# A change to a kernel

A Trainium2 kernel in Tile. Each change is traced through the code before it is run; then its result is given, and at the end why.

## The inputs

From the reference program:

~~~python
D_MODEL = 1024
BATCH = 1
SEQ = 512
DEPTH = 1
F_WIDTH = D_MODEL
F_GROUPS = 4
F_GROUP_DIM = F_WIDTH // F_GROUPS
M_WIDTH = 2 * D_MODEL
M_HEADS = 4
M_HEAD_DIM = M_WIDTH // M_HEADS
QKV_BLOCK = 4
CONV_K = 5
CHUNK = 128
N_BRANCHES = 2
EPS = 1e-6
IN_COLS = 2 * F_WIDTH + 3 * M_WIDTH + N_BRANCHES * D_MODEL
kernel_name = "hybrid_fnet_mlstm_gated_block"
_drawn_inputs = setup_inputs
def setup_inputs(seed: int = 0) -> dict:
    key = jax.random.key(seed)
    ks = jax.random.split(key, 24)
    def nrm(k, shape, scale):
        return jax.random.normal(k, shape, jnp.float32) * scale
    gate_in = 3 * M_WIDTH
    f_bias = jnp.broadcast_to(jnp.linspace(3.0, 6.0, M_HEADS, dtype=jnp.float32), (DEPTH, M_HEADS))
    nb = M_WIDTH // QKV_BLOCK
    return {
        "x": nrm(ks[0], (BATCH, SEQ, D_MODEL), 1.0),
        "norm_w": 1.0 + nrm(ks[1], (DEPTH, D_MODEL), 0.02),
        "w_in": nrm(ks[2], (DEPTH, D_MODEL, IN_COLS), D_MODEL ** -0.5),
        "w_fourier": nrm(ks[3], (DEPTH, F_WIDTH, D_MODEL), F_WIDTH ** -0.5),
        "conv_w": nrm(ks[4], (DEPTH, CONV_K, M_WIDTH), CONV_K ** -0.5),
        "conv_b": nrm(ks[5], (DEPTH, M_WIDTH), 0.02),
        "w_q": nrm(ks[6], (DEPTH, nb, QKV_BLOCK, QKV_BLOCK), QKV_BLOCK ** -0.5),
        "w_k": nrm(ks[7], (DEPTH, nb, QKV_BLOCK, QKV_BLOCK), QKV_BLOCK ** -0.5),
        "w_v": nrm(ks[8], (DEPTH, nb, QKV_BLOCK, QKV_BLOCK), QKV_BLOCK ** -0.5),
        "w_igate_fwd": nrm(ks[9], (DEPTH, gate_in, M_HEADS), 0.1 * gate_in ** -0.5),
        "b_igate_fwd": nrm(ks[10], (DEPTH, M_HEADS), 0.1),
        "w_fgate_fwd": nrm(ks[11], (DEPTH, gate_in, M_HEADS), 0.1 * gate_in ** -0.5),
        "b_fgate_fwd": f_bias + nrm(ks[12], (DEPTH, M_HEADS), 0.01),
        "w_igate_bwd": nrm(ks[13], (DEPTH, gate_in, M_HEADS), 0.1 * gate_in ** -0.5),
        "b_igate_bwd": nrm(ks[14], (DEPTH, M_HEADS), 0.1),
        "w_fgate_bwd": nrm(ks[15], (DEPTH, gate_in, M_HEADS), 0.1 * gate_in ** -0.5),
        "b_fgate_bwd": f_bias + nrm(ks[16], (DEPTH, M_HEADS), 0.01),
        "hnorm_w": 1.0 + nrm(ks[17], (DEPTH, M_WIDTH), 0.02),
        "skip_w": 1.0 + nrm(ks[18], (DEPTH, M_WIDTH), 0.02),
        "w_mlstm": nrm(ks[19], (DEPTH, M_WIDTH, D_MODEL), M_WIDTH ** -0.5),
        "w_out": nrm(ks[20], (DEPTH, D_MODEL, D_MODEL), D_MODEL ** -0.5),
        "final_norm_w": 1.0 + nrm(ks[21], (D_MODEL,), 0.02),
    }
def setup_inputs(seed=0):
    import zlib
    import numpy as np
    out = dict(_drawn_inputs(seed))
    spreads = {}
    factors = {'norm_w': 3.095,
     'conv_b': 3.349,
     'w_igate_fwd': 3.915,
     'b_igate_fwd': 64.0,
     'w_fgate_fwd': 8.0,
     'w_igate_bwd': 3.878,
     'b_igate_bwd': 26.019,
     'w_fgate_bwd': 8.0,
     'hnorm_w': 53.285,
     'skip_w': 25.273,
     'final_norm_w': 7.58}
    for name, (base, spread) in spreads.items():
        noise = np.random.default_rng([zlib.crc32(name.encode()), seed]).standard_normal(out[name].shape)
        drawn = base * np.exp(spread * noise) if base else spread * noise
        out[name] = __import__('jax').numpy.asarray(drawn.astype(out[name].dtype))
    for name, factor in factors.items():
        out[name] = (out[name] * factor).astype(out[name].dtype)
    return out
~~~

## The kernel

This version passes the check below.

~~~python
from contextlib import ExitStack
import concourse.bass as bass
import concourse.tile as tile
from concourse import mybir
from concourse._compat import with_exitstack
F32 = mybir.dt.float32
F32R = mybir.dt.float32r
AF = mybir.ActivationFunctionType
ALU = mybir.AluOpType
AX = mybir.AxisListType
S = 512
D = 1024
P = 128
NH = 4
EPS = 1e-6
NRAW = 3
NWARM = 12
XO = (4, 5, 6, 7, 8, 9, 10, 11, 12, 13, 14, 15, 0, 1, 2, 3)
NU0 = 3
SSQ_AT, RB_AT = (2, 2), (3, 2)
LOAD_AT, FOLD_AT, CONV_AT, DRAIN_AT = 1, 9, 5, 8
Z_FIRST = 3
V_NW, V_CB, V_CW, V_HN, V_SK = 0, 8, 24, 104, 120
V_WQ, V_WV, V_WK, V_WKR, V_END = 136, 200, 264, 328, 584
C_ID, C_MASK, C_BSEL, C_SEL, C_END = 0, 128, 160, 168, 296
F_CC, F_ST, F_ROW, F_END = 0, 514, 1026, 1155
@with_exitstack
def hybrid_block(ctx: ExitStack, tc, xT, xn, units, vecs, gates, gbias, consts, dft, fnw, out):
    nc = tc.nc
    te, ve, se, gp = nc.tensor, nc.vector, nc.scalar, nc.gpsimd
    top = ctx.enter_context(tc.tile_pool(name="top", bufs=1))
    ps = ctx.enter_context(tc.tile_pool(name="ps", bufs=4, space=bass.MemoryType.PSUM))
    count = [0]
    def tl(tag, shape, dtype=F32, bufs=1):
        count[0] += 1
        return top.tile(shape, dtype, tag=tag, name=f"{tag}_{count[0]}", bufs=bufs)
    def bank(tag, cols=512, rows=P):
        count[0] += 1
        return ps.tile([rows, cols], F32, tag=tag, name=f"{tag}_{count[0]}", bufs=4)
    def t2k(dtype=F32, cols=S):
        return tl("t2k", [P, cols], dtype, bufs=3)
    def hi_of(dst, src, scale=1.0):
        se.activation(dst, src, AF.Copy, scale=scale)
    def lo_of(dst, src, hi):
        ve.tensor_tensor(out=dst, in0=src, in1=hi.bitcast(F32), op=ALU.subtract)
    def pin(ins, on=True):
        return tc.keep_in_program_order(ins) if on else ins
    def mm3(acc, wh, wl, xh, xl, start, stop, pinned=False):
        pin(te.matmul(acc, wh, xh, start=start, stop=False), pinned)
        te.matmul(acc, wh, xl, start=False, stop=False)
        te.matmul(acc, wl, xh, start=False, stop=stop)
    nunits = units.shape[0]
    raws, split = {}, {}
    state = {"raw": 0, "split": 0, "next": 0}
    def fetch():
        i = state["raw"]
        if i < nunits:
            raws[i] = tl("raw", [P, 1024], bufs=NRAW)
            nc.sync.dma_start(raws[i], units[i])
            state["raw"] += 1
    def raw_unit(i):
        while state["raw"] <= i:
            fetch()
        return raws.pop(i)
    def prepare():
        i = state["split"]
        if i < nunits - 8:
            r = raw_unit(i)
            hi = tl("whi", [P, 1024], F32R, bufs=2)
            lo = tl("wlo", [P, 1024], F32R, bufs=2)
            hi_of(hi, r)
            lo_of(lo, r, hi)
            split[i] = (hi, lo)
            state["split"] += 1
            fetch()
    def unit():
        i = state["next"]
        while state["split"] < min(i + 2, nunits - 8):
            prepare()
        state["next"] += 1
        return split.pop(i)
    ones = tl("ones", [P, P])
    gp.memset(ones, 1.0)
    mhalf = tl("mhalf", [P, 1])
    gp.memset(mhalf, -0.5)
    warm = tl("warm", [P, 1])
    se.activation(warm, mhalf, AF.Silu)
    junk = bank("wk")
    for n in range(NWARM):
        te.matmul(junk[:, 0:P], ones, ones, start=True, stop=True)
    vc = tl("vecs", [P, V_WKR])
    def col(o):
        return vc[:, o : o + 1]
    xt = [tl(f"{('vhi', 'vlo')[k // 4]}{k % 4}", [P, S]) for k in range(8)]
    nc.sync.dma_start(vc[:, 0:8], vecs[:, 0:8])
    x_hi = [tl(f"hhi{k}", [P, 2, S], F32R) for k in range(4)]
    x_lo = [tl(f"hlo{k}", [P, 2, S], F32R) for k in range(4)]
    def hv(t, k):
        return t[k // 2][:, k % 2, :]
    def load_x(k):
        nc.sync.dma_start(xt[k], xT[k])
        hi_of(hv(x_hi, k), xt[k], scale=col(V_NW + k))
        ve.scalar_tensor_tensor(out=hv(x_lo, k), in0=xt[k], scalar=col(V_NW + k), in1=hv(x_hi, k).bitcast(F32),
                                op0=ALU.mult, op1=ALU.subtract)
    def load_part(i, n):
        if n == 0:
            raws[i] = tl("raw", [P, 1024], bufs=NRAW)
            if i < 2:
                split[i] = (tl("whi", [P, 1024], F32R, bufs=2), tl("wlo", [P, 1024], F32R, bufs=2))
            else:
                split[i] = (tl("so0", [P, 1024], F32R), tl("so1", [P, 1024], F32R))
        hs = slice(n * S, (n + 1) * S)
        nc.sync.dma_start(raws[i][:, hs], units[i][:, hs])
        hi_of(split[i][0][:, hs], raws[i][:, hs])
        lo_of(split[i][1][:, hs], raws[i][:, hs], split[i][0][:, hs])
    state["raw"] = state["split"] = NU0
    for k in range(8):
        load_x(k)
        if k % 4 == 0:
            for i in range(NU0):
                load_part(i, k // 4)
    for i in range(NU0):
        raws.pop(i)
    nc.sync.dma_start(vc[:, 8:V_WKR], vecs[:, 8:V_WKR])
    wkr = tl("a_col", [P, 16, 4, 4])
    nc.sync.dma_start(wkr, vecs[:, V_WKR:V_END].rearrange("p (i c d) -> p i c d", i=16, c=4))
    ident_c = tl("consts", [P, C_END])
    nc.sync.dma_start(ident_c, consts)
    ident = ident_c[:, C_ID : C_ID + P]
    mask = ident_c[:, C_MASK : C_MASK + 32]
    for n in range(2):
        fetch()
    def wview(name):
        return vc[:, name : name + 64].rearrange("p (i d) -> p i d", i=16)
    sqs = []
    for g in range(2):
        part = []
        for k in range(4):
            sq = tl(f"{('sa', 'sb')[g]}{k}", [P, S])
            se.activation(sq, xt[4 * g + k], AF.Square)
            part.append(sq)
        for k in range(1, 4):
            ve.tensor_tensor(out=part[0], in0=part[0], in1=part[k], op=ALU.add)
        sqs.append(part[0])
    w_gate = [tl(f"wf{j}", [P, 16, 32], F32R) for j in range(2)]
    m4 = tl("m4", [P, 16, 4])
    prod = tl("em_r", [P, 16, 4, 4])
    ve.tensor_tensor(out=prod, in0=wkr, in1=wview(V_WQ).unsqueeze(2).to_broadcast([P, 16, 4, 4]), op=ALU.mult)
    ve.tensor_reduce(out=m4, in_=prod, axis=AX.X, op=ALU.add)
    ve.tensor_scalar(out=m4, in0=m4, scalar1=float(512.0 ** -0.5), scalar2=None, op0=ALU.mult)
    grep, folded = {}, []
    def load_gates():
        for n, t in enumerate(("sa1", "sa2", "sa3", "sb1", "sb2", "sb3")):
            j, half = n // 2, n % 2
            grep[j, half] = tl(t, [P, 8, 16, 4])
            src = gates[:, j, 8 * half : 8 * half + 8].rearrange("p i (g d) -> p i g d", d=4)
            pin(nc.sync.dma_start(grep[j, half], src))
    def fold_gates():
        folded.append(True)
        folds = [tl("sa0", [P, 2, 16, 16]), tl("sb0", [P, 1, 16, 16])]
        for j, off in enumerate((V_WQ, V_WK, V_WV)):
            dst = folds[j // 2][:, j % 2]
            for half in range(2):
                hs = slice(8 * half, 8 * half + 8)
                g = grep[j, half]
                w = wview(off)[:, hs].unsqueeze(2).to_broadcast([P, 8, 16, 4])
                pin(gp.tensor_tensor(out=g, in0=g, in1=w, op=ALU.mult))
                ve.tensor_reduce(out=dst[:, hs, :], in_=g, axis=AX.X, op=ALU.add)
        f = folds[0]
        ve.tensor_tensor(out=f[:, 0], in0=f[:, 0], in1=f[:, 1], op=ALU.add)
        for j in range(2):
            src = folds[j][:, 0]
            se.activation(w_gate[j][:, :, 0:16], src, AF.Copy)
            ve.tensor_tensor(out=w_gate[j][:, :, 16:32], in0=src, in1=w_gate[j][:, :, 0:16].bitcast(F32), op=ALU.subtract)
    gate_ps = bank("wk", rows=32)
    pending = []
    xm, xc = {}, {}
    def gate_mm(item, last):
        p, i, ops = item
        n = 0
        for j, (h, l) in enumerate(ops):
            for r in (h, l):
                te.matmul(gate_ps, w_gate[j][:, i, :], r, start=p == 0 and n == 0, stop=last and n == 3)
                n += 1
    rb = tl("rb", [P, S])
    rc = tl("rc", [P, 4])
    def norm_rows():
        ssq = bank("wk", cols=4)
        for b in range(4):
            for g in range(2):
                te.matmul(ssq[:, b : b + 1], sqs[g][:, b * P : (b + 1) * P], ones[:, 0:1], start=g == 0, stop=g == 1)
        ve.tensor_scalar(out=rc, in0=ssq, scalar1=1.0 / D, scalar2=EPS, op0=ALU.mult, op1=ALU.add)
        gp.tensor_tensor(out=rc, in0=rc, in1=mhalf[:, 0:1].to_broadcast([P, 4]), op=ALU.pow)
    def norm_bcast():
        diag = tl("sa15", [P, 4, P])
        ve.tensor_tensor(out=diag, in0=ident.unsqueeze(1).to_broadcast([P, 4, P]),
                         in1=rc.unsqueeze(2).to_broadcast([P, 4, P]), op=ALU.mult)
        rbp = bank("wk")
        te.matmul(rbp, ones, diag.rearrange("p b c -> p (b c)"), start=True, stop=True)
        se.activation(rb, rbp, AF.Copy)
    slots = ["plo", "so", "phi", "vhi", "vlo"]
    kept = []
    def conv(i):
        p = len(xc)
        while pending and pending[0][0] <= (p - 5 if p < 12 else p - 4):
            if not folded:
                fold_gates()
            gate_mm(pending.pop(0), False)
        src = xm[i]
        cv = t2k()
        cw = [col(V_CW + 5 * i + k) for k in range(5)]
        se.activation(cv, src, AF.Identity, scale=cw[2], bias=col(V_CB + i))
        for k, o, s in ((0, slice(2, 512), slice(0, 510)), (1, slice(1, 512), slice(0, 511)),
                        (3, slice(0, 511), slice(1, 512)), (4, slice(0, 510), slice(2, 512))):
            ve.scalar_tensor_tensor(out=cv[:, o], in0=src[:, s], scalar=cw[k], in1=cv[:, o], op0=ALU.mult, op1=ALU.add)
        if p >= 12:
            xmh, xml, xch, xcl = (tl(f"{t}{i}", [P, S], F32R) for t in ("vhi", "vlo", "phi", "plo"))
            kept.append((xch, xcl))
        elif p % 5 == 1:
            pr = [tl(f"so{n}", [P, 2, S], F32R) for n in range(2)]
            xmh, xml, xch, xcl = pr[0][:, 0, :], pr[0][:, 1, :], pr[1][:, 0, :], pr[1][:, 1, :]
        else:
            xmh, xml, xch, xcl = (tl(f"{slots[p % 5]}{n}", [P, S], F32R) for n in range(4))
        hi_of(xmh, src)
        lo_of(xml, src, xmh)
        xc[i] = tl(f"sb{i}", [P, S])
        se.activation(xc[i], cv, AF.Silu)
        hi_of(xch, xc[i])
        lo_of(xcl, xc[i], xch)
        pending.append((p, i, ((xch, xcl), (xmh, xml))))
    def proj(hooks={}):
        wh, wl = unit()
        acc = bank("acc")
        for k in range(8):
            if k in hooks:
                hooks[k]()
            ks = slice(k * P, (k + 1) * P)
            mm3(acc, wh[:, ks], wl[:, ks], hv(x_hi, k), hv(x_lo, k), k == 0, k == 7, k in hooks)
        return acc
    def evac(dst, acc, func=None):
        ve.tensor_tensor(out=dst, in0=acc, in1=rb, op=ALU.mult)
        if func:
            se.activation(dst, dst, func)
    sz = []
    def new_sz():
        z2 = [tl(f"sz{n}", [P, 2, S]) for n in range(2)]
        sz.extend(z2[n // 2][:, n % 2, :] for n in range(4))
    def z_unit(d):
        if not sz:
            new_sz()
        evac(sz[d], proj(), AF.Silu)
    ready, waiting = [], []
    for n, (kind, i) in enumerate([("z", 0)] + [("x", i) for i in XO]):
        hooks = {}
        for (at, k), fn in ((SSQ_AT, norm_rows), (RB_AT, norm_bcast)):
            if at == n:
                hooks[k] = fn
        acc = proj(hooks)
        if kind == "z":
            new_sz()
            waiting.append((None, sz[i], acc, AF.Silu))
        else:
            xm[i] = tl(f"sa{i}", [P, S])
            waiting.append((i, xm[i], acc, None))
        if n >= RB_AT[0]:
            for j, *args in waiting:
                evac(*args)
                if j is not None:
                    ready.append(j)
            waiting.clear()
        if n == LOAD_AT:
            load_gates()
        if n == FOLD_AT and not folded:
            fold_gates()
        if n >= CONV_AT and ready:
            conv(ready.pop(0))
        while n >= DRAIN_AT and ready:
            conv(ready.pop(0))
        while folded and len(pending) > (1 if n < DRAIN_AT else 2):
            gate_mm(pending.pop(0), False)
    for d in range(1, Z_FIRST):
        z_unit(d)
    while pending:
        item = pending.pop(0)
        gate_mm(item, not pending)
    a_col = tl("a_col", [P, 4, 64])
    em_r = tl("em_r", [P, S], F32R)
    mx_r = tl("mx_r", [P, S], F32R)
    bsel = tl("bsel", [P, 8], F32R)
    def gate_chain():
        gb = tl("gb", [64, 2])
        nc.sync.dma_start(gb, gbias)
        graw = t2k()
        se.activation(graw[0:32, :], gate_ps, AF.Copy)
        spare = [tl(t, [64, 2, S]) for t in ("so0", "so1")]
        s0, s1, s2, s3 = spare[0][:, 0, :], spare[0][:, 1, :], spare[1][:, 0, :], spare[1][:, 1, :]
        s4, s5 = tl("wf2", [64, S]), tl("wf3", [64, S])
        ig, z, e, u, w = s0, s1, s2, s3, s4
        for j, t in enumerate((ig, z)):
            sp = bank("acc", rows=64)
            te.matmul(sp, ident_c[0:32, C_SEL + 64 * j : C_SEL + 64 * j + 64], graw[0:32, :], start=True, stop=True)
            se.activation(t[0:32, :], sp[0:32, :], AF.Identity, bias=gb[0:32, j : j + 1])
            se.activation(t[32:64, ::-1], sp[32:64, :], AF.Identity, bias=gb[32:64, j : j + 1])
        se.activation(e, z, AF.Abs)
        se.activation(e, e, AF.Exp, scale=-1.0)
        ve.tensor_scalar(out=u, in0=e, scalar1=1.0, scalar2=None, op0=ALU.add)
        ve.scalar_tensor_tensor(out=w, in0=u, scalar=-1.0, in1=e, op0=ALU.add, op1=ALU.subtract)
        se.activation(u, u, AF.Ln)
        ve.scalar_tensor_tensor(out=w, in0=z, scalar=0.0, in1=w, op0=ALU.min, op1=ALU.add)
        ve.tensor_tensor(out=w, in0=w, in1=u, op=ALU.subtract)
        fc = e
        ve.tensor_tensor_scan(out=fc, data0=ones[0:64, 0:1].to_broadcast([64, S]), data1=w, initial=0.0,
                              op0=ALU.mult, op1=ALU.add)
        a, mx = u, z
        ve.tensor_tensor(out=a, in0=ig, in1=fc, op=ALU.subtract)
        ve.tensor_tensor_scan(out=mx, data0=a, data1=a, initial=0.0, op0=ALU.max, op1=ALU.max)
        ve.tensor_tensor(out=fc, in0=fc, in1=mx, op=ALU.add)
        an, mxn, mn = s5, s0, s4
        for dst, srct in ((an, a), (mxn, mx), (mn, fc)):
            ve.tensor_copy(dst[0:32, :], srct[0:32, :])
            ve.tensor_copy(dst[32:64, ::-1], srct[32:64, :])
        for dst, srct in ((mx_r, mxn), (em_r, mn)):
            se.activation(dst[0:64, :], srct, AF.Copy)
            ve.tensor_tensor(out=dst[64:128, :], in0=srct, in1=dst[0:64, :].bitcast(F32), op=ALU.subtract)
        se.activation(bsel, ident_c[:, C_BSEL : C_BSEL + 8], AF.Copy)
        return an
    def gate_cols(an):
        tp = bank("acc", cols=256)
        for b in range(4):
            te.transpose(tp[:, b * 64 : (b + 1) * 64], an[:, b * P : (b + 1) * P], ident[0:64, 0:64])
        ve.tensor_copy(a_col.rearrange("p b r -> p (b r)"), tp)
    half = tl("half", [P, 2, 2])
    gp.memset(half, 0.0)
    for dr in range(2):
        gp.memset(half[:, dr, dr : dr + 1], 1.0)
    half_r = tl("half_r", [P, 2, P], F32R)
    se.activation(half_r.rearrange("p r (j m) -> p r j m", j=2), half.unsqueeze(3).to_broadcast([P, 2, 2, 64]), AF.Copy)
    u_hi, u_lo = {}, {}
    rows = gate_chain()
    for h in range(NH):
        c0 = 4 * h
        mb = tl("t2k", [P, 4, 32, 4], bufs=3)
        mh = tl("mhi", [P, 4, P], F32R)
        ml = tl("mlo", [P, 4, P], F32R)
        mk = mask.unsqueeze(1).unsqueeze(3).to_broadcast([P, 4, 32, 4])
        ve.tensor_tensor(out=mb, in0=m4[:, c0 : c0 + 4, :].unsqueeze(2).to_broadcast([P, 4, 32, 4]), in1=mk, op=ALU.mult)
        mbf = mb.rearrange("p i n c -> p i (n c)")
        hi_of(mh, mbf)
        lo_of(ml, mbf, mh)
        xh, xl, qh, ql = [], [], [], []
        for d in range(4):
            if h == 0:
                xh.append(kept[d][0])
                xl.append(kept[d][1])
                continue
            a_, b_ = tl(f"phi{d}", [P, S], F32R), tl(f"plo{d}", [P, S], F32R)
            hi_of(a_, xc[c0 + d])
            lo_of(b_, xc[c0 + d], a_)
            xh.append(a_)
            xl.append(b_)
        for d in range(4):
            acc = bank("wk")
            mm3(acc, mh[:, d, :], ml[:, d, :], xh[d], xl[d], True, True)
            a_, b_ = tl(f"vhi{d}", [P, S], F32R), tl(f"vlo{d}", [P, S], F32R)
            hi_of(a_, acc)
            lo_of(b_, acc, a_)
            qh.append(a_)
            ql.append(b_)
        vb = tl("mhi", [P, 4, 32, 4])
        gp.tensor_tensor(out=vb, in0=wview(V_WV)[:, c0 : c0 + 4, :].unsqueeze(2).to_broadcast([P, 4, 32, 4]), in1=mk, op=ALU.mult)
        vbf = vb.rearrange("p i n c -> p i (n c)")
        def decay():
            ws = [tl(f"wf{b}", [P, 640]) for b in range(4)]
            for dr in range(2):
                bc = bank("acc")
                te.matmul(bc, bsel[:, 4 * dr + h : 4 * dr + h + 1].to_broadcast([P, P]), mx_r, start=True, stop=True)
                for b in range(4):
                    n = (b + 1) * P
                    o, s = (slice(n, 640), slice(b * P, S)) if dr == 0 else (slice(0, n), slice(0, n))
                    r = 32 * dr + h
                    se.activation(ws[b][:, o], bc[:, s], AF.Exp, scale=-1.0, bias=a_col[:, b, r : r + 1])
            for b in range(4):
                n = (b + 1) * P
                blk = ws[b][:, n : n + P]
                gp.affine_select(out=blk, in_=blk, compare_op=ALU.is_ge, fill=0.0, base=0,
                                 pattern=[[1, P]], channel_multiplier=-1)
                blk = ws[b][:, n - P : n]
                gp.affine_select(out=blk, in_=blk, compare_op=ALU.is_ge, fill=0.0, base=0,
                                 pattern=[[-1, P]], channel_multiplier=1)
            return ws
        if h > 0:
            ws = decay()
        sps = []
        for b in range(4):
            sp = bank("wk")
            bs = slice(b * P, (b + 1) * P)
            for d in range(4):
                mm3(sp, xh[d][:, bs], xl[d][:, bs], qh[d], ql[d], d == 0, d == 3)
            sps.append(sp)
        if h > 0:
            sz.clear()
        else:
            for d in range(Z_FIRST, 4):
                z_unit(d)
            gate_cols(rows)
            ws = decay()
        ops = [bank("acc") for _ in range(4)]
        def o_unit(n):
            wh, wl = unit()
            for k2 in range(2):
                k = 2 * n + k2
                for t in range(4):
                    ts = slice(t * P, (t + 1) * P)
                    ks = slice(k2 * S, (k2 + 1) * S)
                    te.matmul(ops[t], hv(x_hi, k)[:, ts], wh[:, ks], start=k == 0, stop=False)
                    te.matmul(ops[t], hv(x_hi, k)[:, ts], wl[:, ks], start=False, stop=False)
                    te.matmul(ops[t], hv(x_lo, k)[:, ts], wh[:, ks], start=False, stop=k == 7)
        o_unit(0)
        so2 = [tl(f"so{n}", [P, 2, S]) for n in range(2)]
        so = [so2[t // 2][:, t % 2, :] for t in range(4)]
        def o_gate():
            for t in range(4):
                se.activation(so[t], ops[t], AF.Sigmoid, scale=rc[:, t : t + 1])
        for b in range(4):
            n = (b + 1) * P
            ve.tensor_tensor(out=ws[b][:, 0:n], in0=sps[b][:, 0:n], in1=ws[b][:, 0:n], op=ALU.mult)
            ve.tensor_tensor(out=ws[b][:, n:640], in0=sps[b][:, n - P : S], in1=ws[b][:, n:640], op=ALU.mult)
        sf, sb_ = t2k(), t2k()
        for acc, first, rest, off in ((sf, 0, (1, 2, 3), P), (sb_, 3, (2, 1, 0), 0)):
            for b in rest:
                n = (b + 1) * P
                rng = slice(n - P, S) if off else slice(0, n)
                wr = slice(n, 640) if off else slice(0, n)
                if b == rest[0]:
                    full = slice(P, 640) if off else slice(0, S)
                    keep = slice(0, P) if off else slice(n, S)
                    keepw = slice(P, 2 * P) if off else slice(n, S)
                    ve.tensor_copy(acc[:, keep], ws[first][:, keepw])
                    fr = slice(2 * P, 640) if off else slice(0, n)
                    ve.tensor_tensor(out=acc[:, rng], in0=ws[first][:, fr], in1=ws[b][:, wr], op=ALU.add)
                else:
                    ve.tensor_tensor(out=acc[:, rng], in0=acc[:, rng], in1=ws[b][:, wr], op=ALU.add)
        o_unit(1)
        em, bc, den = tl("phi2", [P, S]), bank("wk"), bank("wk")
        halves = [slice(0, 64), slice(64, 128)]
        bw = tl("plo2", [P, 2, 64], F32R)
        se.activation(bw, bsel.bitcast(F32).rearrange("p (r i) -> p r i", r=2)[:, :, h : h + 1].to_broadcast([P, 2, 64]), AF.Copy)
        te.matmul(bc, bw.rearrange("p r m -> p (r m)"), em_r, start=True, stop=True)
        for dr, acc in enumerate((sf, sb_)):
            sh, sl = tl(f"vhi{3 - dr}", [P, S], F32R), tl(f"vlo{3 - dr}", [P, S], F32R)
            hi_of(sh, acc)
            lo_of(sl, acc, sh)
            for part, rr in enumerate((sh, sl)):
                te.matmul(den, half_r[:, dr, :], rr,
                          start=dr == 0 and part == 0, stop=dr == 1 and part == 1)
        se.activation(em, bc, AF.Exp, scale=-1.0)
        r = t2k()
        se.activation(r, den, AF.Abs)
        ve.tensor_tensor(out=r, in0=r, in1=em, op=ALU.max)
        ve.reciprocal(out=r, in_=r)
        rs = [tl(t, [P, S]) for t in ("phi3", "plo3")]
        for dr in range(2):
            for hp in halves:
                se.activation(rs[dr][hp], r[halves[dr]], AF.Copy)
        o_unit(2)
        whi, wlo = [], []
        for b in range(4):
            n = (b + 1) * P
            ve.tensor_tensor(out=ws[b][:, n:640], in0=rs[0][:, n - P : S], in1=ws[b][:, n:640], op=ALU.mult)
            ve.tensor_tensor(out=ws[b][:, 0:n], in0=rs[1][:, 0:n], in1=ws[b][:, 0:n], op=ALU.mult)
            ve.tensor_tensor(out=ws[b][:, n - P : n], in0=ws[b][:, n - P : n], in1=ws[b][:, n : n + P], op=ALU.add)
            a_, b_ = tl(f"phi{b}", [P, 640], F32R), tl(f"plo{b}", [P, 640], F32R)
            hi_of(a_, ws[b])
            lo_of(b_, ws[b], a_)
            whi.append(a_)
            wlo.append(b_)
        vh, vl = [], []
        for b in range(4):
            vp = bank("wk")
            for d in range(4):
                ds = slice(d * P, (d + 1) * P)
                te.matmul(vp[:, ds], xm[c0 + d][:, b * P : (b + 1) * P], vbf[:, d, :], start=True, stop=True)
            a_, b_ = tl(f"vhi{b}", [P, S], F32R), tl(f"vlo{b}", [P, S], F32R)
            hi_of(a_, vp)
            lo_of(b_, vp, a_)
            vh.append(a_)
            vl.append(b_)
        o_unit(3)
        o_gate()
        if h > 0:
            z_unit(0)
        ss = tl("ss", [P, 4], bufs=2)
        for t in range(4):
            pv = bank("wk")
            for b in range(4):
                o = (t if t <= b else t + 1) * P
                mm3(pv, whi[b][:, o : o + P], wlo[b][:, o : o + P], vh[b], vl[b], b == 0, b == 3)
            ve.tensor_tensor(out=so[t], in0=pv, in1=so[t], op=ALU.mult)
            sq = t2k()
            se.activation(sq, so[t], AF.Square, accum_out=ss[:, t : t + 1])
            r = tl("rr", [P, 1], bufs=4)
            gp.tensor_scalar(out=r, in0=ss[:, t : t + 1], scalar1=1.0 / 512, scalar2=EPS, op0=ALU.mult, op1=ALU.add)
            gp.tensor_tensor(out=r, in0=r, in1=mhalf, op=ALU.pow)
            ve.tensor_scalar(out=so[t], in0=so[t], scalar1=r, scalar2=None, op0=ALU.mult)
        for d in range(4):
            if h > 0 and d > 0:
                z_unit(d)
            c = c0 + d
            se.activation(xc[c], xc[c], AF.Copy, scale=col(V_SK + c))
        for d in range(4):
            c = c0 + d
            tp = bank("wk")
            for t in range(4):
                te.transpose(tp[:, t * P : (t + 1) * P], so[t][:, d * P : (d + 1) * P], ident)
            uu = t2k()
            ve.scalar_tensor_tensor(out=uu, in0=tp, scalar=col(V_HN + c), in1=xc[c], op0=ALU.mult, op1=ALU.add)
            ve.tensor_tensor(out=uu, in0=uu, in1=sz[d], op=ALU.mult)
            u_hi[c] = tl(f"sa{c}", [P, S], F32R)
            u_lo[c] = tl(f"sb{c}", [P, S], F32R)
            hi_of(u_hi[c], uu)
            lo_of(u_lo[c], uu, u_hi[c])
    mg = []
    for j in range(8):
        t = tl(f"{('vhi', 'vlo')[j // 4]}{j % 4}", [P, S])
        evac(t, proj(), AF.Sigmoid)
        mg.append(t)
    for j in range(8):
        acc = bank("acc")
        for half in range(2):
            wh, wl = unit()
            for k in range(8):
                c = 8 * half + k
                ks = slice(k * P, (k + 1) * P)
                mm3(acc, wh[:, ks], wl[:, ks], u_hi[c], u_lo[c], c == 0, c == 15)
        ve.tensor_tensor(out=mg[j], in0=acc, in1=mg[j], op=ALU.mult)
    d_ch = tl("wf0", [P, 2, 257])
    d_pos = tl("wf1", [P, 512])
    d_row = tl("wf2", [1, 129])
    nc.sync.dma_start(d_ch, dft[:, F_CC:F_ST].rearrange("p (c k) -> p c k", c=2))
    nc.sync.dma_start(d_pos, dft[:, F_ST:F_ROW])
    nc.sync.dma_start(d_row, dft[0:1, F_ROW:F_END])
    mid = tl("plo2", [P, 2, P])
    mid_l = tl("plo3", [1, P])
    gp.memset(mid, 0.0)
    gp.memset(mid_l, 0.0)
    def stage1(g, xf):
        lv = tl(f"so{g % 2}", [P, 2, 2, 256])
        xe, xo = lv[:, 0], lv[:, 1]
        fe = tl(f"phi{g % 2}", [P, 2, 257])
        fo = tl(f"plo{g % 2}", [P, 2, 256])
        fwd, rev = xf[:, :, 1:256], xf[:, :, 511:256:-1]
        ve.tensor_tensor(out=xe[:, :, 1:256], in0=fwd, in1=rev, op=ALU.add)
        ve.tensor_tensor(out=xo[:, :, 1:256], in0=fwd, in1=rev, op=ALU.subtract)
        x0, xmid = xf[:, :, 0:1], xf[:, :, 256:257]
        gp.tensor_tensor(out=fe[:, :, 0:1], in0=x0, in1=xmid, op=ALU.add)
        gp.tensor_tensor(out=fe[:, :, 129:130], in0=x0, in1=xmid, op=ALU.subtract)
        gp.memset(fo[:, :, 0:1], 0.0)
        ve.tensor_tensor(out=fe[:, :, 1:128], in0=xe[:, :, 1:128], in1=xe[:, :, 255:128:-1], op=ALU.add)
        ve.tensor_tensor(out=fe[:, :, 130:257], in0=xe[:, :, 1:128], in1=xe[:, :, 255:128:-1], op=ALU.subtract)
        ve.tensor_tensor(out=fo[:, :, 1:128], in0=xo[:, :, 1:128], in1=xo[:, :, 255:128:-1], op=ALU.subtract)
        ve.tensor_tensor(out=fo[:, :, 128:255], in0=xo[:, :, 1:128], in1=xo[:, :, 255:128:-1], op=ALU.add)
        ve.tensor_copy(fe[:, :, 128:129], xe[:, :, 128:129])
        ve.tensor_copy(fo[:, :, 255:256], xo[:, :, 128:129])
        uv = tl(f"phi{2 + g % 2}", [P, 514])
        ul = tl(("half_r", "em_r")[g % 2], [1, 129])
        p1 = bank("wk")
        for n, o in enumerate((0, 129)):
            for c in range(2):
                te.matmul(p1[:, 129 * n : 129 * n + 129], fe[:, c, o : o + P], d_ch[:, c, 0:129], start=c == 0, stop=c == 1)
        se.activation(uv[:, 0:258], p1[:, 0:258], AF.Copy)
        p2 = bank("wk")
        for n in range(2):
            for c in range(2):
                te.matmul(p2[:, P * n : P * n + P], fo[:, c, P * n : P * n + P], d_ch[:, c, 129:257], start=c == 0, stop=c == 1)
        for c in range(2):
            te.matmul(p2[0:1, 256:385], fe[:, c, 128:129], d_ch[:, c, 0:129], start=c == 0, stop=c == 1)
        se.activation(uv[:, 258:514], p2[:, 0:256], AF.Copy)
        ve.tensor_copy(ul, p2[0:1, 256:385])
        for n in range(2):
            gp.tensor_copy(mid[:, n, 32 * g : 32 * g + 1], uv[:, 129 * n + 128 : 129 * n + 129])
        gp.tensor_copy(mid_l[:, 32 * g : 32 * g + 1], ul[:, 128:129])
        return uv, ul
    ys = {}
    ev, od = d_pos[:, 0:129], d_pos[:, 129:257]
    def stage2(g, uv, ul):
        ab = bank("wk")
        te.matmul(ab[:, 0:257:2], uv[:, 0:128], ev, start=True, stop=False)
        te.matmul(ab[:, 0:257:2], ul[:, 0:128], d_row, start=False, stop=True)
        te.matmul(ab[:, 1:256:2], uv[:, 129:257], od, start=True, stop=True)
        te.matmul(ab[:, 258:511:2], uv[:, 258:386], d_pos[:, 257:384], start=True, stop=True)
        te.matmul(ab[:, 257:512:2], uv[:, 386:514], d_pos[:, 384:512], start=True, stop=True)
        bsb = tl(("mhi", "mlo")[g % 2], [P, 255])
        se.activation(bsb, ab[:, 257:512], AF.Copy)
        for n, (o1, o2) in enumerate(((ALU.subtract, ALU.add), (ALU.add, ALU.subtract))):
            y = tl(f"sa{2 * g + n}", [P, S])
            ve.tensor_tensor(out=y[:, 1:256], in0=ab[:, 1:256], in1=bsb, op=o1)
            ve.tensor_tensor(out=y[:, 511:256:-1], in0=ab[:, 1:256], in1=bsb, op=o2)
            ve.tensor_copy(y[:, 0:257:256], ab[:, 0:257:256])
            ys[2 * g + n] = y
    def middle():
        cr = bank("wk")
        te.matmul(cr[:, 0:257:2], mid[:, 0, :], ev, start=True, stop=False)
        te.matmul(cr[:, 0:257:2], mid_l, d_row, start=False, stop=True)
        te.matmul(cr[:, 1:256:2], mid[:, 1, :], od, start=True, stop=True)
        for g in range(4):
            row = cr[32 * g : 32 * g + 1, :]
            y = ys[2 * g + 1]
            se.activation(y[0:1, 0:257], row[:, 0:257], AF.Copy)
            se.activation(y[0:1, 511:256:-1], row[:, 1:256], AF.Copy)
    xfs, uvs = {}, {}
    for g in range(4):
        xf = tl(f"sz{g % 2}", [P, 2, S])
        for n in range(2):
            evac(xf[:, n, :], proj())
        xfs[g] = xf
        if g > 0:
            uvs[g - 1] = stage1(g - 1, xfs.pop(g - 1))
        if g > 1:
            stage2(g - 2, *uvs.pop(g - 2))
    f_hi, f_lo = {}, {}
    for n, j in enumerate((0, 2, 4, 6, 1, 3, 5, 7)):
        s_ = t2k()
        evac(s_, proj(), AF.Silu)
        if n == 0:
            uvs[3] = stage1(3, xfs.pop(3))
        if n == 1:
            stage2(2, *uvs.pop(2))
        if n == 2:
            stage2(3, *uvs.pop(3))
            middle()
        y = ys.pop(j)
        ve.tensor_tensor(out=y, in0=y, in1=s_, op=ALU.mult)
        f_hi[j] = tl(f"sa{8 + j}", [P, S], F32R)
        f_lo[j] = tl(f"sb{8 + j}", [P, S], F32R)
        hi_of(f_hi[j], y)
        lo_of(f_lo[j], y, f_hi[j])
    m_hi, m_lo = [], []
    fn = tl("sz0", [P, D])
    nc.sync.dma_start(fn, fnw)
    for j in range(8):
        ga = t2k()
        evac(ga, proj(), AF.Sigmoid)
        wh, wl = unit()
        acc = bank("acc")
        for k in range(8):
            ks = slice(k * P, (k + 1) * P)
            mm3(acc, wh[:, ks], wl[:, ks], f_hi[k], f_lo[k], k == 0, k == 7)
        ve.tensor_tensor(out=ga, in0=acc, in1=ga, op=ALU.mult)
        ve.tensor_tensor(out=ga, in0=ga, in1=mg[j], op=ALU.add)
        mh_ = tl(f"sa{j}", [P, S], F32R)
        ml_ = tl(f"sb{j}", [P, S], F32R)
        hi_of(mh_, ga)
        lo_of(ml_, ga, mh_)
        m_hi.append(mh_)
        m_lo.append(ml_)
    wo = {}
    for n in range(8):
        r = raw_unit(nunits - 8 + n)
        if n == 0 or n >= 4:
            th, tlo = ("so0", "so1") if n == 0 else (f"hhi{n - 4}", f"hlo{n - 4}")
            hi, lo = tl(th, [P, 2, S], F32R), tl(tlo, [P, 2, S], F32R)
            rv = r.rearrange("p (k c) -> p k c", k=2)
            hi_of(hi, rv)
            lo_of(lo, rv, hi)
            for k2 in range(2):
                wo[2 * n + k2] = (hi[:, k2, :], lo[:, k2, :])
        else:
            for k2 in range(2):
                if n < 3:
                    t = ("phi", "plo")[n - 1]
                    hi, lo = tl(f"{t}{2 * k2}", [P, S], F32R), tl(f"{t}{2 * k2 + 1}", [P, S], F32R)
                else:
                    hi, lo = tl(f"wf{2 * k2}", [P, S], F32R), tl(f"wf{2 * k2 + 1}", [P, S], F32R)
                rv = r[:, k2 * S : (k2 + 1) * S]
                hi_of(hi, rv)
                lo_of(lo, rv, hi)
                wo[2 * n + k2] = (hi, lo)
        fetch()
    res = {}
    for t in range(4):
        for half in range(2):
            res[t, half] = tl(f"{('sa', 'sb')[half]}{8 + t}", [P, S])
            nc.sync.dma_start(res[t, half], xn[t * P : (t + 1) * P, half * S : (half + 1) * S])
    for t in range(4):
        ts = slice(t * P, (t + 1) * P)
        pieces = [(0, 0, S), (1, 0, S)] if t < 3 else [(0, 0, S), (1, 0, S // 2), (1, S // 2, S // 2)]
        r = tl("rr", [P, 1], bufs=4)
        for n, (half, c0, w) in enumerate(pieces):
            acc = bank("acc")[:, 0:w]
            cs = slice(c0, c0 + w)
            for k in range(8):
                wh, wl = (v[:, cs] for v in wo[8 * half + k])
                te.matmul(acc, m_hi[k][:, ts], wh, start=k == 0, stop=False)
                te.matmul(acc, m_hi[k][:, ts], wl, start=False, stop=False)
                te.matmul(acc, m_lo[k][:, ts], wh, start=False, stop=k == 7)
            y = res[t, half][:, cs]
            ve.tensor_tensor(out=y, in0=acc, in1=y, op=ALU.add)
            sq = t2k()[:, 0:w]
            ss = tl("fss", [P, 1], bufs=4)
            se.activation(sq, y, AF.Square, scale=1.0 / 32.0, accum_out=ss)
            ve.tensor_tensor(out=y, in0=y, in1=fn[:, half * S + c0 : half * S + c0 + w], op=ALU.mult)
            if n == 0:
                gp.tensor_scalar(out=r, in0=ss, scalar1=EPS, scalar2=None, op0=ALU.add)
            else:
                gp.tensor_tensor(out=r, in0=r, in1=ss, op=ALU.add)
        gp.tensor_tensor(out=r, in0=r, in1=mhalf, op=ALU.pow)
        se.activation(res[t, 0], res[t, 0], AF.Copy, scale=r)
        ve.tensor_scalar(out=res[t, 1], in0=res[t, 1], scalar1=r, scalar2=None, op0=ALU.mult)
        for half in range(2):
            nc.sync.dma_start(out[ts, half * S : (half + 1) * S], res[t, half])
def _layouts(inputs):
    import numpy as np
    w_in = np.asarray(inputs["w_in"])[0]
    def cols(c0, n=128, perm=None):
        idx = np.arange(c0, c0 + n) if perm is None else perm
        return w_in[:, idx].reshape(8, 128, n).transpose(1, 0, 2).reshape(128, 8 * n)
    def moving(w, c0):
        return [w[2 * i * 128 : (2 * i + 2) * 128, c0 : c0 + 512].reshape(2, 128, 512).transpose(1, 0, 2).reshape(128, 1024)
                for i in range(4)]
    fperm = []
    for g in range(4):
        fperm.append(256 * g + np.arange(128))
        fperm.append(256 * g + np.concatenate([[128], np.arange(255, 128, -1)]))
    us = [cols(4096)] + [cols(2048 + 128 * i) for i in XO]
    for h in range(4):
        z = [cols(4096 + 512 * h + 128 * d) for d in range(4)]
        o = moving(w_in, 6144 + 512 * h)
        us += z[1:] + o if h == 0 else o + z
    us += [cols(9216 + 128 * j) for j in range(8)]
    wm = np.asarray(inputs["w_mlstm"])[0]
    for j in range(8):
        for half in range(2):
            us.append(wm[1024 * half : 1024 * half + 1024, 128 * j : 128 * j + 128]
                      .reshape(8, 128, 128).transpose(1, 0, 2).reshape(128, 1024))
    us += [cols(128 * j) for j in range(8)]
    us += [cols(0, perm=1024 + fperm[j]) for j in (0, 2, 4, 6, 1, 3, 5, 7)]
    wf = np.asarray(inputs["w_fourier"])[0][np.concatenate(fperm)]
    for j in range(8):
        us.append(cols(8192 + 128 * j))
        us.append(wf[:, 128 * j : 128 * j + 128].reshape(8, 128, 128).transpose(1, 0, 2).reshape(128, 1024))
    wo = np.asarray(inputs["w_out"])[0]
    us += moving(wo, 0) + moving(wo, 512)
    units = np.stack(us)
    x = np.asarray(inputs["x"])[0]
    xT = x.T.reshape(8, 128, 512)
    def per_ch(v):
        return np.asarray(v).reshape(-1, 128).T
    def blk(w):
        return np.asarray(w)[0].reshape(16, 128, 4).transpose(1, 0, 2).reshape(128, 64)
    cw = np.asarray(inputs["conv_w"])[0].T.reshape(16, 128, 5).transpose(1, 0, 2).reshape(128, 80)
    wkr = np.repeat(np.asarray(inputs["w_k"])[0].reshape(512, 16), 4, axis=0).reshape(16, 128, 16).transpose(1, 0, 2).reshape(128, 256)
    vecs = np.concatenate([per_ch(inputs["norm_w"][0]), per_ch(inputs["conv_b"][0]), cw, per_ch(inputs["hnorm_w"][0]),
                           per_ch(inputs["skip_w"][0]), blk(inputs["w_q"]), blk(inputs["w_v"]), blk(inputs["w_k"]), wkr], axis=1)
    gw = np.concatenate([np.asarray(inputs[n])[0] for n in ("w_igate_fwd", "w_igate_bwd", "w_fgate_fwd", "w_fgate_bwd")], axis=1)
    gates = np.stack([np.repeat(gw[2048 * j : 2048 * j + 2048].reshape(512, 4, 16).transpose(0, 2, 1).reshape(512, 64), 4, axis=0).reshape(16, 128, 64).transpose(1, 0, 2)
                      for j in range(3)], axis=1)
    gbias = np.zeros((64, 2), np.float32)
    for j, n in enumerate("if"):
        gbias[0:4, j] = np.asarray(inputs[f"b_{n}gate_fwd"])[0]
        gbias[32:36, j] = np.asarray(inputs[f"b_{n}gate_bwd"])[0]
    consts = np.zeros((128, C_END), np.float32)
    consts[:, C_ID : C_ID + 128] = np.eye(128)
    consts[np.arange(128), C_MASK + np.arange(128) // 4] = 1.0
    for dr in range(2):
        for h in range(4):
            consts[32 * dr + h, C_BSEL + 4 * dr + h] = 1.0
            consts[64 + 32 * dr + h, C_BSEL + 4 * dr + h] = 1.0
            for j in range(2):
                for part in range(2):
                    consts[16 * part + 8 * j + 4 * dr + h, C_SEL + 64 * j + 32 * dr + h] = 1.0
    sc = 1.0 / np.sqrt(512.0 * 256.0)
    c = np.arange(256)[:, None]
    k = np.arange(129)[None, :]
    cc = np.concatenate([np.cos(2 * np.pi * (c * k % 256) / 256), np.sin(2 * np.pi * (c * k[:, :128] % 256) / 256)], axis=1)
    p0 = np.arange(128)[:, None]
    pos = [np.cos(2 * np.pi * (p0 * np.arange(0, 257, 2) % 512) / 512), np.cos(2 * np.pi * (p0 * np.arange(1, 256, 2) % 512) / 512),
           np.sin(2 * np.pi * (p0 * np.arange(2, 255, 2) % 512) / 512),
           np.sin(2 * np.pi * ((p0 + 1) * np.arange(1, 256, 2) % 512) / 512)]
    row = np.zeros((128, 129))
    row[0] = np.where(np.arange(129) % 2 == 0, 1.0, -1.0)
    dft = np.concatenate([cc.reshape(2, 128, 257).transpose(1, 0, 2).reshape(128, 514)] + [sc * m for m in pos] + [sc * row],
                         axis=1).astype(np.float32)
    fnw = np.broadcast_to(np.asarray(inputs["final_norm_w"])[None, :], (128, 1024))
    return [("xT", xT), ("xn", x), ("units", units), ("vecs", vecs), ("gates", gates), ("gbias", gbias),
            ("consts", consts), ("dft", dft), ("fnw", fnw)]
def kernel(**inputs):
    import numpy as np
    import concourse.bacc as bacc
    from concourse.bass_utils import run_bass_kernel_spmd
    nc = bacc.Bacc("TRN2", target_bir_lowering=False, num_devices=1)
    arrays, args = {}, []
    for name, a in _layouts(inputs):
        a = np.ascontiguousarray(a)
        arrays[f"in_{name}_dram"] = a
        args.append(nc.dram_tensor(f"in_{name}_dram", a.shape, mybir.dt.from_np(a.dtype), kind="ExternalInput").ap())
    args.append(nc.dram_tensor("out_0_dram", (S, D), F32, kind="ExternalOutput").ap())
    with tile.TileContext(nc, schedule_with_timeline_sim=True) as tc:
        hybrid_block(tc, *args)
    r = run_bass_kernel_spmd(nc, [arrays], core_ids=[0])
    return r.results[0]["out_0_dram"].reshape(1, S, D)
~~~

## The check

Each version is built for the chip and then run in the instruction-level simulator with its race detector on. The run must end, and the outputs must be finite and agree with the reference within bounds. A version can fail by a data race, a semaphore race, a deadlock, NaN or inf, wrong values, a read of memory that it has not written, or a refusal by the build. The simulator fills memory that was never written with NaN and refuses most reads of bytes that still belong to an earlier tile. Tile gives a tile its slot at its first write; tiles of one tag take their slots in the order in which the code first writes them, while other ready work may be reordered; a deadlock over slots is found when the kernel is built.

## Change 1, to the kernel above

~~~diff
--- before.py
+++ after.py
@@ -366,9 +366,12 @@
             lo_of(b_, acc, a_)
             qh.append(a_)
             ql.append(b_)
-        vb = tl("mhi", [P, 4, 32, 4])
+        vb = tl("t2k", [P, 4, 32, 4], bufs=3)
         gp.tensor_tensor(out=vb, in0=wview(V_WV)[:, c0 : c0 + 4, :].unsqueeze(2).to_broadcast([P, 4, 32, 4]), in1=mk, op=ALU.mult)
         vbf = vb.rearrange("p i n c -> p i (n c)")
+        vbh, vbl = tl("mhi", [P, 4, P], F32R), tl("mlo", [P, 4, P], F32R)
+        hi_of(vbh, vbf)
+        lo_of(vbl, vbf, vbh)
         def decay():
             ws = [tl(f"wf{b}", [P, 640]) for b in range(4)]
             for dr in range(2):
@@ -475,11 +478,19 @@
             whi.append(a_)
             wlo.append(b_)
         vh, vl = [], []
+        mh_, ml_ = [], []
+        for d in range(4):
+            t = tl(("phi", "plo")[d % 2] + str(d // 2), [P, S], F32R)
+            hi_of(t, xm[c0 + d])
+            mh_.append(t)
+            ml_.append(xm[c0 + d].bitcast(F32R))
+            lo_of(ml_[-1], xm[c0 + d], t)
         for b in range(4):
             vp = bank("wk")
             for d in range(4):
                 ds = slice(d * P, (d + 1) * P)
-                te.matmul(vp[:, ds], xm[c0 + d][:, b * P : (b + 1) * P], vbf[:, d, :], start=True, stop=True)
+                bs = slice(b * P, (b + 1) * P)
+                mm3(vp[:, ds], mh_[d][:, bs], ml_[d][:, bs], vbh[:, d, :], vbl[:, d, :], True, True)
             a_, b_ = tl(f"vhi{b}", [P, S], F32R), tl(f"vlo{b}", [P, S], F32R)
             hi_of(a_, vp)
             lo_of(b_, vp, a_)
~~~

### Trace

1. The hunks in order.
 - Hunk 1: `vb` moves from tag `mhi` to tag `t2k` (shape [P, 4, 32, 4] F32, three slots). Two F32R tiles of [P, 4, P] are added, `vbh` on `mhi` and `vbl` on `mlo`, filled by `hi_of` (ScalarE) and `lo_of` (VectorE).
 - Hunk 2a: before the V loop, four F32R tiles [P, S] are asked for on tags `phi0`, `plo0`, `phi1`, `plo1` for d = 0..3. Each is filled by `hi_of(t, xm[c0 + d])`. The low part is written in place over `xm[c0 + d]` through a bitcast.
 - Hunk 2b: each single F32 matmul into `vp[:, ds]` becomes `mm3` over the split operands, with `start=True, stop=True`. `bs` names the 128-column slice. PSUM tag `wk` is unchanged.

2. Hunk 1, slots of `t2k`. Before it in a head, `mb` takes a `t2k` slot, and its last readers are `hi_of(mh, mbf)` and `lo_of(ml, mbf, mh)`. Then `vb` takes a slot, and its readers are `hi_of(vbh, vbf)` and `lo_of(vbl, vbf, vbh)`, which stand directly below it. The next takers are `sf, sb_ = t2k(), t2k()`, then `r = t2k()`. With three slots, `vb` is the predecessor of a later tile, and its release needs only the two split instructions. Does any of those wait on a later tile? `vbh` needs the `mhi` slot, which step 3 covers. Nothing else stands in the way.

3. Hunk 1, slots of `mhi` and `mlo`. These tags have one slot. The earlier owners in the head are `mh` and `ml`, last read by `mm3(acc, mh[:, d, :], ml[:, d, :], xh[d], xl[d], True, True)` at d = 3, which is written above `vb`. So `vbh` and `vbl` are first written after those four products, and no product waits on `vbh`. In head 1, `mh` takes the slot again after the V matmuls of head 0. That follows code order. Both tags already hold 128 × 4 × 4 = 2048 bytes per partition, so no space is added.

4. Operand rules for hunk 1. `gp.tensor_tensor(out=vb, ...)` reads and writes SBUF only, which the GPSIMD engine can do. `vbf` is a [P, 4, 128] view, matching `vbh` and `vbl`. Each `vbh[:, d, :]` is [P, 128], and `mh_[d][:, bs]` is [P, 128], so a product has 128 output columns, inside a 512-column bank.

5. Hunk 2b, the accumulation flags. `mm3` issues the first matmul with `start=True` and the next two with `start=False`, into `vp[:, ds]`. Does the d = 1 start spoil d = 0? The Trainium skill's PSUM page says a `first_mm` clears the bits of the whole bank over the written quadrants, but not the data. For b = 0 the order on the queue is three matmuls for d = 0, three for d = 1, then d = 2 and d = 3. The d = 0 group has had all three of its additions before the d = 1 start clears its bits, and nothing is added to columns 0..127 afterwards. MATMULs land in issue order, so the sums stand.

6. Hunk 2a, the in-place low part. `ml_.append(xm[c0 + d].bitcast(F32R))`, then `lo_of(ml_[-1], xm[c0 + d], t)`: VectorE reads `xm` and `t` and writes over `xm` element for element, at the same addresses. Is the original `xm[c0 + d]` needed later? Its uses are `src = xm[i]` in `conv`, all traced in the first loop, and the V matmul that has been replaced. Later, `u_hi[c] = tl(f"sa{c}", ...)` takes the slot. For d = 0 of head 0 this is `xm[0]`, on tag `sa0`. No later line reads the full value. The ScalarE read in `hi_of(t, xm[c0 + d])` precedes the write, as `t` is itself an input of the subtraction.

7. Hunk 2a, who owns `phi0`, `plo0`, `phi1` and `plo1` at that point? Just above stands
 `a_, b_ = tl(f"phi{b}", [P, 640], F32R), tl(f"plo{b}", [P, 640], F32R)`
 with `hi_of(a_, ws[b])`, `lo_of(b_, ws[b], a_)`, `whi.append(a_)`, `wlo.append(b_)`. For b = 0 that puts `whi[0]` on `phi0` and `wlo[0]` on `plo0`; for b = 1, `whi[1]` on `phi1` and `wlo[1]` on `plo1`; for b = 2 and 3 the pairs sit on `phi2`/`plo2` and `phi3`/`plo3`. `tl` has `bufs=1` by default, so each tag has one slot.

8. When do these slots come free? The readers of `whi` and `wlo` stand further down:
 `mm3(pv, whi[b][:, o : o + P], wlo[b][:, o : o + P], vh[b], vl[b], b == 0, b == 3)`
 inside `for t in range(4)`. The last reader of `whi[0]` is t = 3, b = 0, and of `whi[1]` it is t = 3, b = 1. A tile's release depends on all its accessors, so `phi0` is not free until the t = 3 product has read it.

9. The new tile at d = 0: `t = tl("phi0", [P, S], F32R)`, first written by `hi_of(t, xm[c0 + 0])`. It must come after the first write of `whi[0]`, because tiles of one tag are first written in code order. It then needs the release of `whi[0]`, so it waits for the t = 3, b = 0 product.

10. Does that product need the new tile? It reads `vh[0]` and `vl[0]`, which are written by `hi_of(a_, vp)` and `lo_of(b_, vp, a_)` for b = 0. That `vp` is written by `mm3(vp[:, ds], mh_[d][:, bs], ml_[d][:, bs], ...)` for d = 0..3, and `mh_[0]` is the new `phi0` tile. The chain closes: write of the new `phi0` → release of `whi[0]` → pv product → `vh[0]` → `vp` → write of the new `phi0`.

11. Could another order break the ring? Letting the new tile be written before `whi[0]` is barred by the order of first writes within a tag. Every remaining edge is a data dependence or the single slot. Tag `phi0` has no second slot, and its larger shape (640 columns against 512) only sets the slot's size. The same ring exists for `plo0` through `wlo[0]`, and for `phi1` and `plo1` through `whi[1]` and `wlo[1]`.

12. Is it met on the first trip? With h = 0 the earlier owners of `phi0` and `plo0` are the `kept` operands used by the score products, and these are released in good time. The ring forms at the new d = 0 tile in head 0, before any head ends.

13. Weighing. The `t2k` move, the reused `mhi` and `mlo`, the accumulation flags and the in-place low part all close. The tags of hunk 2a do not: four new tiles need slots whose owners are still to be read by work that depends on the new tiles. This holds on every schedule, and a deadlock over slots is found when the kernel is built, so no numbers would be produced. The forecast is a deadlock at build in head 0.

Verdict before the run: it deadlocks (chance of passing: 3 in 100).

### Result

The version deadlocked.

~~~text
DeadlockException: Deadlock detected!
Tile phi0_322_1546 (needed by I-1547, InstActivation from kernel.py::43) is waiting for a slot of tag 'phi0' of pool 'top' (bufs=1); all of that tag's slots are held by phi0_314_1521.
Tile plo0_323_1549 (needed by I-1550, InstActivation from kernel.py::43) is waiting for a slot of tag 'plo0' of pool 'top' (bufs=1); all of that tag's slots are held by plo0_315_1522.
Tile phi1_324_1552 (needed by I-1553, InstActivation from kernel.py::43) is waiting for a slot of tag 'phi1' of pool 'top' (bufs=1); all of that tag's slots are held by phi1_316_1528.
Tile plo1_325_1555 (needed by I-1556, InstActivation from kernel.py::43) is waiting for a slot of tag 'plo1' of pool 'top' (bufs=1); all of that tag's slots are held by plo1_317_1529.
Tile phi2_377_1807 (needed by I-1809, InstActivation from kernel.py::43) is waiting for a slot of tag 'phi2' of pool 'top' (bufs=1); all of that tag's slots are held by phi2_318_1535.
Tile phi3_379_1811 (needed by I-1813, InstActivation from kernel.py::43) is waiting for a slot of tag 'phi3' of pool 'top' (bufs=1); all of that tag's slots are held by phi3_320_1542.
Tile so0_413_1963 (needed by I-2210, InstActivation from kernel.py::426) is waiting for a slot of tag 'so0' of pool 'top' (bufs=1); all of that tag's slots are held by so0_293_1409.
Tile so1_414_1964 (needed by I-2212, InstActivation from kernel.py::426) is waiting for a slot of tag 'so1' of pool 'top' (bufs=1); all of that tag's slots are held by so1_294_1410.
Tile acc_466_2222 (needed by I-2223, InstMatmult from kernel.py::49) is waiting for a slot of tag 'acc' of pool 'ps' (bufs=4); all of that tag's slots are held by acc_406_1929, acc_407_1930, acc_408_1931, acc_409_1932.
Tile whi_480_2331 (needed by I-2333, InstActivation from kernel.py::43) is waiting for a slot of tag 'whi' of pool 'top' (bufs=2); all of that tag's slots are held by whi_458_2180, whi_463_2216.
[cut]
~~~

## Trying a fix

Steps 9 to 11 found this ring. The message's first four lines name it: `phi0_322` to `plo1_325` are the new high parts, waiting on holders `phi0_314` to `plo1_317`, which are `whi` and `wlo` of b = 0 and 1. The list is cut.

~~~diff
--- before.py
+++ after.py
@@ -481,5 +481,5 @@
         mh_, ml_ = [], []
         for d in range(4):
-            t = tl(("phi", "plo")[d % 2] + str(d // 2), [P, S], F32R)
+            t = tl(f"vhi{d}", [P, S], F32R)
             hi_of(t, xm[c0 + d])
             mh_.append(t)
~~~

The earlier owners of `vhi0` to `vhi3` are `qh` and `sh`, whose readers are their own `lo_of` and the score and `den` products, none needing V. Each `vh[b]` now waits for all four `vp` tiles; the four `wk` banks hold exactly these, so no ring forms. No space is added. The remaining risk is the low part written through a bitcast of an F32 tile, which the build has not yet judged. A pass is likely. Chance of passing: 77 in 100.

The patched version was refused by the build.

~~~text
DOES NOT COMPILE: [INTERNAL_ERROR] [NCC_INLA001] Unhandled exception with message: === BIR verification failed ===
Reason: Instruction output is consumed by FP32r matmult I-1561 but is not rounded to FP32r
Instruction: I-914
Opcode: TensorTensor
Instruction Source: (TensorTensor: I-914)Source Kernel "kernel:"File "kernel.py",line 241
Output index: 0
Argument AP:
Access Pattern: [[512,128],[1,512]]
Offset: 0
Memory Location: {sa0_191_913}@SB<0,106624>(128x2048)#Internal DebugInfo: <sa0_191_913||[128, 512]>
[cut]
~~~

### A second try, on top of the first

The first fault is gone: the slots no longer ring, and a second fault that the deadlock hid now shows. The build refuses I-914, a TensorTensor at line 241 (`evac`) writing `sa0_191_913`, which is `xm[0]`: its F32 output is consumed by FP32r matmult I-1561. The change's `ml_.append(xm[c0 + d].bitcast(F32R))` set that off. `lo_of` does write the rounded low part there, but in the same memory location as the F32 write by `evac`, and the refusal names that earlier write. The low part needs a tile of its own, written only as F32R. The same line serves all four d and every head. `vlo0` to `vlo3` fit: their owners `ql` and `sl` are read only by score and `den` products. The rest of the message is cut.

~~~diff
--- before.py
+++ after.py
@@ -484,5 +484,5 @@
             hi_of(t, xm[c0 + d])
             mh_.append(t)
-            ml_.append(xm[c0 + d].bitcast(F32R))
+            ml_.append(tl(f"vlo{d}", [P, S], F32R))
             lo_of(ml_[-1], xm[c0 + d], t)
         for b in range(4):
~~~

Every operand of the V products is now written only as F32R, in its own tile, so the refusal has no subject left. Each `vl[b]` waits for the four `vp` tiles, as `vh[b]` already does, and the four `wk` banks hold them; no space is added. What remains is the order of the groups sharing a bank: a start issued before an earlier group's last addition would spoil it, but queue order should hold. A pass is likely. Chance of passing: 88 in 100.

The patched version passed the check.

The run confirms that the ring and the refusal are both gone and that the values agree, in the simulator; the patched version was not run on a chip. Both faults are cured, and the split V product is kept. Given up are the in-place low part and an overlap: `hi_of(a_, vp)` for b = 0 now waits until the products for b = 3 have read `vhi0`. The first edit was run alone and removed the ring; the second was run only on top of it and removed the refusal.

## Why change 1 failed

The code decides the first fault: `tl` defaults to `bufs=1`, and first writes of a tag keep code order, so a new tile cannot precede its owner's last reader, and here that reader depends on the new tile.

The build decides the second. An FP32r matmul wants its operand written rounded, and the check went back to `evac`, although `lo_of` had since written over every element through the bitcast. By the code the product would have read the same rounded low part in either place, so the second edit meets the build's check and changes no value. A bitcast gives a view of the same location; it does not make a new tile.

Before the change `te.matmul` read `xm[c0 + d]` and `vbf` as F32, so the V loop needed no slots for split operands and put no FP32r reader on `xm`.

On a chip. The build stops while the instructions are being ordered, so no program exists and nothing reaches a chip.

The trace in hindsight. The forecast was right and so was its cause. Steps 7 to 10 decided it, and step 11 extended it to the other three tags.

Step 13 is false where it says that the in-place low part closes. Step 6 weighed the order of reads and writes and later uses, but not the dtype with which `xm` was first written; once the ring was gone the build refused exactly that.

The accumulation flags of step 5 have since been run: the patched version keeps `mm3` with four groups in one bank, and its values agree.

To carry over. When a change adds a tile on a tag, find the earlier tile whose slot it must take (with one slot, the tag's owner just before it in the code), and check that no remaining use of that earlier tile depends on the new one. When it feeds an FP32r matmul through a bitcast, check every write to the tile underneath.
